# A change to a kernel

A Trainium2 kernel in raw Bass. Each change is traced through the code before it is run; then its result is given, and at the end why.

## The inputs

From the reference program:

~~~python
D_MODEL = 1024
BATCH = 1
SEQ = 256
DEPTH = 2
N_MIXERS = 2
SSM_EXPAND = 2
D_INNER = SSM_EXPAND * D_MODEL
HEAD_DIM = 64
N_SSM_HEADS = D_INNER // HEAD_DIM
N_GROUPS = 4
HEADS_PER_GROUP = N_SSM_HEADS // N_GROUPS
D_STATE = 128
SSM_CONV = 4
CONV_DIM = D_INNER + 2 * N_GROUPS * D_STATE
IN_PROJ_DIM = 2 * D_INNER + 2 * N_GROUPS * D_STATE + N_SSM_HEADS
CHUNK = 128
CF_KERNEL = 31
N_MEM = 256
XA_HEADS = 4
XA_HEAD_DIM = D_MODEL // XA_HEADS
D_FF = 2816
FFN_CONV = 3
EPS = 1e-6
_first_inputs = first_inputs
_narrow_inputs = first_inputs
PLE_DIM = 256
D_FF_2 = 4 * D_MODEL
NORM_EPS = 1e-6
ROPE_THETA = 500000.0
ROPE_FRACTION = 4
Q_BLOCK = 128
SB_HEADS = 8
SB_HEAD_DIM = 64
DIFF_HEADS = 4
DIFF_HEAD_DIM = 64
DIFF_V_DIM = 2 * DIFF_HEAD_DIM
SB_WIDTH = SB_HEADS * SB_HEAD_DIM
DIFF_QK_WIDTH = DIFF_HEADS * 2 * DIFF_HEAD_DIM
DIFF_V_WIDTH = DIFF_HEADS * DIFF_V_DIM
EVEN_IN_WIDTH = 3 * SB_WIDTH + 2 * DIFF_QK_WIDTH + DIFF_V_WIDTH
MOBA_HEADS = 16
MOBA_BLOCK = 256
def setup_inputs(seed=0):
    out = dict(first_inputs(seed))
    for name, value in second_inputs(seed + 1).items():
        if name != "x":
            out[name + "_2"] = value
    for name, value in third_inputs(seed + 2).items():
        if name != "x":
            out[name + "_3"] = value
    return out
def setup_inputs(seed=0):
    import zlib
    import numpy as np
    out = dict(_drawn_inputs(seed))
    spreads = {}
    factors = {'diff_lam_q1_2': 3.185,
     'diff_lam_k1_2': 2.752,
     'diff_lam_q2_2': 4.681,
     'diff_lam_k2_2': 3.238,
     'ple_norm_2': 2.827,
     'attn_norm_w_3': 4.043,
     'hg_lower_bound_3': 3.491,
     'hg_out_norm_w_3': 5.549,
     'mla_q_norm_w_3': 8.0,
     'mla_kv_norm_w_3': 8.0,
     'ffn_norm_w_3': 3.725,
     'router_group_b_3': 31.192,
     'router_expert_b_3': 8.0,
     'final_norm_w_3': 7.839}
    for name, (base, spread) in spreads.items():
        noise = np.random.default_rng([zlib.crc32(name.encode()), seed]).standard_normal(out[name].shape)
        drawn = base * np.exp(spread * noise) if base else spread * noise
        out[name] = __import__('jax').numpy.asarray(drawn.astype(out[name].dtype))
    for name, factor in factors.items():
        out[name] = (out[name] * factor).astype(out[name].dtype)
    return out
~~~

## The kernel

This version passes the check below. Parts that the changes do not touch are left out, as marked.

~~~python
import math
from contextlib import ExitStack
import numpy as np
import concourse.bass as bass
from concourse import mybir
F32 = mybir.dt.float32
I32 = mybir.dt.int32
ACT = mybir.ActivationFunctionType
ALU = mybir.AluOpType
AX = mybir.AxisListType
P = 128
T = 256
D = 1024
# ... lines 14 to 16 left out
MOE_DOUBLES, HELD = 6, 10
UNIT = 8 * T
# ... lines 19 to 22 left out
NEXP = 64
# ... lines 24 to 46 left out
def whole(*names):
# ... lines 48 to 90 left out
DENSE_UNITS = _unit
EXPERT_UNITS = 6
# ... lines 93 to 106 left out
CON = {"ident": 0, "ones": 128, "upto": 256, "from": 384, "cmask": 512, "iota": 896, "eps": 960, "order": 961, "late": 969, "share": 1033}
# ... lines 108 to 123 left out
        self.eng, self.sem, self.n = eng, sem, 0
# ... lines 125 to 150 left out
def program(nc, io):
    with ExitStack() as ctx:
        def sb(name, shape, dt=F32):
            return ctx.enter_context(nc.sbuf_tensor(name, shape, dt))
        W = sb("weight_ring", [P, SLOTS, 8, T])
        X = sb("residual", [P, DC, T])
        H = sb("normed_residual", [P, DC, T])
        XG = sb("gained_residual", [P, DC, T])
        A = sb("arena", [P, ARENA, T])
        VT = sb("vectors", [P, NVEC])
        CT = sb("constants", [P, NCON])
# ... lines 162 to 167 left out
        PB = [ctx.enter_context(nc.psum_tensor(f"bank{b}", [P, 512], F32)) for b in range(8)]
        sem = {n: ctx.enter_context(nc.semaphore(n)) for n in SEMS}
# ... lines 170 to 174 left out
        ident = CT[:, CON["ident"]:CON["ident"] + P]
# ... lines 176 to 196 left out
        def wait_pair(eng, name, p):
# ... lines 198 to 201 left out
            else:
                eng.wait_ge(sem["unit_used"], units_done(name, p))
            return bank_of(name, p)
        def half_pe(pe, name, p, m, src, tokens=False, ready=None):
# ... lines 206 to 210 left out
            for kc in range(chunks):
# ... lines 212 to 219 left out
                if m == 1 and (kc % 8 == 7 or kc == chunks - 1):
                    mm.then_inc(sem["part_done"] if (name, p) in PART_AT else sem["unit_used"], 1)
# ... lines 222 to 225 left out
        def sweep_step_pe(pe, pairs, src, kc, first=0, last=7, arrival=True):
            for name, p in pairs:
# ... lines 228 to 236 left out
                if kc == last:
                    mm.then_inc(sem["unit_used"], 1)
# ... lines 239 to 254 left out
        def sums_pool(eng, own, name, base=SQ):
# ... lines 256 to 289 left out
        def gain_dve(dve, norm, p, gain, swept=None):
            if swept and p == 0:
                dve.wait_ge(sem["unit_used"], units_done(*swept))
# ... lines 293 to 310 left out
        def copy_pair_act(act, name, p, dst, func=ACT.Identity):
            b = wait_pair(act, name, p)
            nc.scalar.activation(dst, bank(b), func).then_inc(evac[b], 1)
# ... lines 314 to 343 left out
        def copy_out_act(act, name, base, func=ACT.Identity, tokens=0):
            for p in range(LIN[name][1]):
                dst = token_pair(base, p, tokens) if tokens else A[:, base + 2 * p:base + 2 * p + 2, :]
# ... lines 347 to 387 left out
        def pts_act(act, b, src, causal):
# ... lines 389 to 392 left out
            nc.scalar.activation(flat(PTS + 2 * (b % 2), 2)[:, 0:n], src[:, 0:n], ACT.Identity).then_inc(sem["pts_ready"], 1)
        def o_act(act, b, dst, src):
            act.wait_ge(sem["o_mm"], b + 1)
            nc.scalar.activation(dst, src, ACT.Identity).then_inc(sem["o_evac"], 1)
        def attend_act(act, heads, a0, b0, comps, causal, out):
            for i in range(heads + 2):
# ... lines 399 to 403 left out
                if i >= 2:
                    dst, src = out(i - 2, PB[2 + (b0 + i - 2) % 2])
# ... lines 406 to 486 left out
        def rope_pool(pool, own, k, temp):
            r, dst = 12 + k, mla_rope[k]
# ... lines 489 to 500 left out
        def load_pool(pool, dst, src):
            pool.dma_start(dst, src).then_inc(sem["aux_in"], 16)
# ... lines 503 to 666 left out
            ins.then_inc(sem["conv_base"], 1)
        def silu_act(act, k):
            wait_x(act, k)
            nc.scalar.activation(x_pair(k), x_pair(k), ACT.Silu).then_inc(sem["xbc_ready"], 1)
        def ssm_slot_act(act, s):
            if s in CR_AT:
# ... lines 673 to 681 left out
                if i % 4 == 0:
# ... lines 683 to 685 left out
                    nc.scalar.activation(flat(STATE + 2 * (g % 2), 2), PB[6][:, :], ACT.Identity).then_inc(sem["st_ready"], 1)
# ... lines 687 to 703 left out
        def ssm_act(act, own):
# ... lines 705 to 725 left out
            for s in range(SLOTS1):
                ssm_slot_act(act, s)
                if s == CB_AT:
                    act.wait_ge(sem["cb_mm"], 3)
                    nc.scalar.activation(flat(BTOK, 2), PB[2][:, :], ACT.Identity).then_inc(sem["btok_ready"], 1)
        def x_conv_dve(dve, own, k):
            p = SSM_X[k]
            dve.wait_ge(sem["conv_base"], k + 1)
# ... lines 734 to 845 left out
        def ssm_pool(pool, own):
# ... lines 847 to 851 left out
            wait_load(pool, "rows")
# ... lines 853 to 1008 left out
        XK, XV = {0: 0, 1: 76}, {0: 8, 1: 48}
# ... lines 1010 to 1071 left out
        def memory_copy_act(act, name, p):
            l = int(name[-1])
            dst = token_pair(XV[l], p, D) if name.startswith("xa_v") else A[:, XK[l] + 2 * p:XK[l] + 2 * p + 2, :]
# ... lines 1075 to 1118 left out
        FF, UG, UV = 0, 22, 26
# ... lines 1120 to 1172 left out
        def seventh_pe(out, left, right, c, opened, closed):
            for k in range(c):
                mm = nc.tensor.matmul(out, left[:, k], right[:, k], start=(opened and k == 0), stop=(closed and k == c - 1),
                                      skip_group_check=True)
            return mm
        def ffn_block_pe(pe, l, n):
# ... lines 1179 to 1181 left out
            if name == "ffn_in":
                first, last, src, at, mix = True, True, H, 0, h_mixed
            else:
                first, last, src, at, mix = g == 0, g == 2, A, FF + 8 * g, lambda k: ffn_mixed(l, g, k)
# ... lines 1186 to 1203 left out
            seventh_pe(b0[:, 384:512], ffn_sums(l, n, 3), src[:, at + c:at + 2 * c, hi], c, False,
                       last).then_inc(sem["unit_used"], 1)
        def ffn_sums_dve(dve, own, l, n):
# ... lines 1207 to 1209 left out
            if n >= 2:
                dve.wait_ge(sem["unit_used"], ffn_unit(l, n - 2) + 1)
# ... lines 1212 to 1227 left out
        def ffn_out_dve(dve, own, l, n):
# ... lines 1229 to 1234 left out
            dve.wait_ge(sem["unit_used"], ffn_unit(l, n) + 1)
# ... lines 1236 to 1284 left out
        def ffn_act(act, own, l):
# ... lines 1286 to 1306 left out
                    ins.then_inc(sem["conv_base"], 1)
# ... lines 1308 to 1315 left out
            if l == 0:
                act.wait_ge(sem["unit_used"], units_done("ffn_out0", 2))
                for k in range(CF_K):
                    ins = nc.scalar.activation(diag(k), ident, ACT.Identity, scale=vec("dw_w", k * 8 + PE_TILE))
                ins.then_inc(sem["conv_base"], 1)
# ... lines 1321 to 1329 left out
            dve.wait_ge(sem["conv_base"], CB0[l] + p + 1)
# ... lines 1331 to 1436 left out
            pe.wait_ge(sem["conv_base"], CB0[1])
# ... lines 1438 to 1461 left out
        def conf_act(act, own):
# ... lines 1463 to 1486 left out
            nc.scalar.activation(cvt(PE_TILE), PB[6][:, 0:T], ACT.Identity, bias=vec("dw_b", PE_TILE)).then_inc(sem["cv_base"], 1)
# ... lines 1488 to 1602 left out
        def stick_scores_pe(j):
            for lo, hi, k0, q0 in ((0, T, 0, 0), (T, 384, P, P)):
                for e in range(2):
                    rows = slice(64 * e, 64 * e + 64)
# ... lines 1607 to 1652 left out
        def stick_out_act(act, j):
            act.wait_ge(sem["so_mm"], j + 2)
            nc.scalar.activation(A[:, EO + j // 2, :], PB[7][:, 0:T], ACT.Identity).then_inc(sem["so_evac"], 2)
# ... lines 1656 to 1658 left out
        EVEN_SRC = {"ab_bq": BQ, "ab_bk": BK, "ab_bv": BV, "ab_aq": AQ, "ab_ak": AK, "ab_av": AV}
# ... lines 1660 to 1674 left out
        def even_slot_pe(pe, s):
            v = flat(BV, 4).rearrange("p (m n) -> p m n", m=2)
            if s in DIFF_S[::2]:
# ... lines 1678 to 1684 left out
                for lo, hi, q, k in ((0, P, 0, P), (P, 384, P, T)):
                    for c in range(2):
                        rows = slice(64 * c, 64 * c + 64)
# ... lines 1688 to 1788 left out
        def even_copy_act(act, i):
            name, p, tokens = even_pair(i)
            base = EVEN_SRC[name]
# ... lines 1792 to 1858 left out
        MOBA_SRC = {"mb_q": MQ, "mb_k": MK, "mb_v": MVT}
# ... lines 1860 to 1869 left out
        def moba_slot_pe(pe, s):
# ... lines 1871 to 1873 left out
            if h is not None and h % 2 == 0:
# ... lines 1875 to 1877 left out
                for lo, hi, q, k in ((0, P, 0, P), (P, 384, P, T)):
                    for e in range(2):
                        rows = slice(64 * e, 64 * e + 64)
# ... lines 1881 to 1916 left out
        def moba_copy_act(act, name, p):
            base = MOBA_SRC[name]
            copy_pair_act(act, name, p, token_pair(base, p, D) if name == "mb_v" else A[:, base + 2 * p:base + 2 * p + 2, :])
        def moba_slot_act(act, s):
# ... lines 1921 to 1924 left out
            if h is not None and h % 2:
                act.wait_ge(sem["o_mm"], B0["moba"] + h + 1)
                nc.scalar.activation(A[:, MO + h // 2, :], PB[7][:, 0:T], ACT.Identity).then_inc(sem["o_evac"], 2)
# ... lines 1928 to 2022 left out
        def product_pe(out, left, right, opened, closed):
            for c in range(4):
                mm = nc.tensor.matmul(out, left[:, c], right[:, c], start=(opened and c == 0), stop=(closed and c == 3),
                                      skip_group_check=True)
            return mm
        def block_pe(pe, l, k):
            u, q, first, last = block_unit(l, k), block_pair(k), opens(k), closes(k)
            w = W[:, u % SLOTS]
            b0, b1 = PB[4 + 2 * (q % 2)], PB[5 + 2 * (q % 2)]
            if k < FF1_BLOCKS:
                src, mix_of, base = H, mixed_h, 0
            else:
                g = (k - FF1_BLOCKS) % 4
                src, mix_of, base = A, (lambda n: mixed(g, n)), 8 * g
# ... lines 2037 to 2050 left out
            product_pe(b0[:, 256:384], summed(k, 1), mix_of(1), False, last)
            product_pe(b1[:, 256:384], summed(k, 2), mix_of(2), False, last)
            product_pe(b0[:, 384:512], summed(k, 3), src[:, base + 4:base + 8, hi], False, last).then_inc(sem["unit_used"], 1)
        def block_sums_dve(dve, own, l, k):
# ... lines 2055 to 2057 left out
            if k >= 2:
                dve.wait_ge(sem["unit_used"], block_unit(l, k - 2) + 1)
# ... lines 2060 to 2065 left out
        def mix_early_dve(own, src, base, mix_of):
            own(nc.vector.tensor_tensor(mix_of(0), src[:, base:base + 4, hi], src[:, base:base + 4, lo], ALU.subtract))
            own.wait()
            own(nc.vector.tensor_tensor(mix_of(2), src[:, base + 4:base + 8, hi], src[:, base:base + 4, hi], ALU.subtract))
        def mix_late_dve(own, src, base, mix_of):
            own(nc.vector.tensor_tensor(mix_of(1), src[:, base + 4:base + 8, hi], mix_of(0), ALU.subtract))
            own.wait()
            nc.vector.tensor_tensor(mix_of(3), src[:, base + 4:base + 8, lo], mix_of(1),
                                    ALU.subtract).then_inc(sem["block_ready"], 1)
        def block_out_dve(dve, own, l, k, out):
            q = block_pair(k)
            b0, b1 = PB[4 + 2 * (q % 2)], PB[5 + 2 * (q % 2)]
            dve.wait_ge(sem["unit_used"], block_unit(l, k) + 1)
# ... lines 2079 to 2090 left out
        def mlp_pe(pe, l):
            sweep_pe(pe, f"mlp{l}", whole(f"ff1_{l}")[0:MLP_SWEEP], 4)
# ... lines 2093 to 2097 left out
        def mlp_act(act, own, l):
            std_act(act, f"mlp{l}")
            for p in range(16):
# ... lines 2101 to 2103 left out
                elif p < MLP_WHOLE:
# ... lines 2105 to 2117 left out
        def mlp_dve(dve, own, l):
# ... lines 2119 to 2129 left out
            for k in range(BLOCKS):
# ... lines 2131 to 2145 left out
                elif closes(k):
# ... lines 2147 to 2157 left out
        def ple_pe(pe, l):
            wait_load(pe, "p1")
            linear_pe(pe, f"proj{l}", tiles(PIN + 2 * l))
            sweep_pe(pe, f"ple{l}", whole(f"gate{l}")[0:2], 2)
# ... lines 2162 to 2220 left out
        def sides(base, half, m, side):
            v = flat(base + 4 * half, 4).rearrange("p (b s m) -> p b s m", s=2, m=m)
# ... lines 2223 to 2282 left out
        def mla_slot_pe(pe, s):
# ... lines 2284 to 2286 left out
            if h is not None:
# ... lines 2288 to 2293 left out
                rows = slice(64 * (h % 2), 64 * (h % 2) + 64)
                out = PB[4 + a % 2]
                for lo, hi, q, k in ((0, P, 0, P), (P, 384, P, T)):
                    nc.tensor.matmul(out[:, lo:hi], A[:, QN + h, q:q + P], A[:, KN + h, 0:k], start=True, stop=False)
                    mm = nc.tensor.matmul(out[:, lo:hi], A[rows, QR + h // 2, q:q + P], A[rows, LAT + 5, 0:k], start=False,
# ... lines 2299 to 2301 left out
            if h is not None:
# ... lines 2303 to 2306 left out
            if h is not None:
# ... lines 2308 to 2338 left out
        def b3_sums(n, k):
            base = ((53, 61), (24, 16))[n >= 4][n % 2]
            return flat(base + 2 * k, 2).rearrange("p (c m) -> p c m", c=4)
# ... lines 2342 to 2348 left out
        def b3_block_pe(pe, n):
# ... lines 2350 to 2366 left out
            seventh_pe(b0[:, 384:512], b3_sums(n, 3), src[:, at + 4:at + 8, hi], 4, False, True).then_inc(sem["unit_used"], 1)
# ... lines 2368 to 2372 left out
        def b3_sums_dve(dve, own, n):
# ... lines 2374 to 2376 left out
            if n >= 2:
                dve.wait_ge(sem["unit_used"], unit_of(*B3_UNITS[n - 2], 0) + 1)
# ... lines 2379 to 2384 left out
        def b3_out_dve(dve, own, n):
# ... lines 2386 to 2390 left out
            dve.wait_ge(sem["unit_used"], unit_of(*B3_UNITS[n], 0) + 1)
# ... lines 2392 to 2411 left out
        def block3_pe(pe):
            sweep_pe(pe, "b3_in", whole("hf"), 2, second_stats_pe)
# ... lines 2414 to 2456 left out
        def slot3_act(act, s):
# ... lines 2458 to 2472 left out
            if 7 <= s < SLOTS3 and s % 2 == 0:
# ... lines 2474 to 2476 left out
                elif s < 23:
                    copy_pair_act(act, "hg", p, A[:, HG + 2 * p:HG + 2 * p + 2, :], ACT.Silu)
                elif s < 31:
                    copy_pair_act(act, "ga", p, A[:, GA + 2 * p:GA + 2 * p + 2, :], ACT.Sigmoid)
                elif s < 39:
                    copy_pair_act(act, "gb", p, A[:, GB + 2 * p:GB + 2 * p + 2, :], ACT.Sigmoid)
            h = mla_head(s - 2)
            if h is not None:
                pts_act(act, B0["mla"] + h, PB[6], True)
            h = mla_head(s - 3)
            if h is not None:
                o_act(act, B0["mla"] + h, A[:, QN + h, :], PB[7][:, 0:T])
            h = mla_head(s)
            if h is not None:
# ... lines 2491 to 2495 left out
            if s == HO_AT:
                for q in range(4):
                    act.wait_ge(sem["ho_mm"], q + 1)
                    nc.scalar.activation(flat(HQ + 2 * q, 2), PB[4 + q][:, :], ACT.Identity).then_inc(sem["ho_evac"], 1)
# ... lines 2500 to 2554 left out
        def level_take_dve(dve, j):
# ... lines 2556 to 2559 left out
            else:
                if i > 1:
                    dve.wait_ge(sem["lev_taken"], j - 1)
                mask = (masks[:, i - 1, :] if i < LEVELS - 1 else ident).unsqueeze(1).broadcast_to([P, 2, P])
# ... lines 2564 to 2571 left out
        def slot3_dve(dve, own, s):
# ... lines 2573 to 2586 left out
            if h is not None:
                weights_dve(dve, own, A0["mla"] + h, 1, True)
            h = mla_head(s)
            if h is not None:
# ... lines 2591 to 2690 left out
        def block3_pool(pool, own):
# ... lines 2692 to 2705 left out
            pool.wait_ge(sem["unit_used"], units_done("hg", 3))
# ... lines 2707 to 2730 left out
        EPAD = NEXP + 4
        WTE = A[:, 7, 0:2 * EPAD].rearrange("p (c e) -> p c e", c=2)
        RANK = A[:, 24, 0:2 * EPAD].rearrange("p (c e) -> p c e", c=2)
        WIDE_SEL = NEXP + BLOCKS_MOE + 1
        SEL = tmp(2, WIDE_SEL)
        RANKED = SEL[:, :, 0:NEXP + BLOCKS_MOE]
        RANK2, TR2 = tmp(NEXP), tmp(BLOCKS_MOE)
        TR = SEL[:, :, NEXP + BLOCKS_MOE]
# ... lines 2739 to 2747 left out
        def route_pair_pe(pe, p):
# ... lines 2749 to 2751 left out
            for t in (2 * p, 2 * p + 1):
                for c in range(2):
                    mm = nc.tensor.matmul(PB[7][:, 72 * c:72 * c + 72], XG[:, t, c * P:c * P + P], WR[:, t, :],
                                          start=(t == 0 and c == 0), stop=(t == 7), skip_group_check=True)
# ... lines 2756 to 2759 left out
            for c in range(2):
                for t in (2 * p, 2 * p + 1):
                    mm = nc.tensor.transpose(PB[4 + p % 2][:, T * c + P * (t % 2):T * c + P * (t % 2) + P],
                                             XG[:, t, c * P:c * P + P], ident)
            mm.then_inc(sem["htok_mm"], 1)
        def htok_act(act, p):
            act.wait_ge(sem["htok_mm"], p + 1)
            nc.scalar.activation(HTOK[:, :, T * p:T * p + T], bank(4 + p % 2), ACT.Identity).then_inc(sem["htok_ready"], 1)
        def token_stats_pe(pe, first, last):
            for t in range(first, last):
                for c in range(2):
                    mm = nc.tensor.matmul(PB[6][:, c:c + 1], A[:, SQF + t, c * P:c * P + P], ones[:, 0:1],
                                          start=(t == 0 and c == 0), stop=(t == 7), skip_group_check=True)
            return mm
        def seed_pe(pe, b):
            nc.tensor.matmul(PB[4 + b][:, :], ident, X[:, 2 * b:2 * b + 2, :], start=True, stop=True)
# ... lines 2776 to 2784 left out
        def per_expert(dst, c, of):
            return nc.vector.tensor_tensor(dst.rearrange("p (g e) -> p g e", g=8),
                                           GOH[:, c, :].unsqueeze(2).broadcast_to([P, 8, 8]),
                                           of[:, c, :].unsqueeze(1).broadcast_to([P, 8, 8]), ALU.mult)
        def router_dve(dve, own):
# ... lines 2790 to 2800 left out
            for c in range(2):
                own(nc.vector.tensor_reduce(SEL[:, c, NEXP:NEXP + BLOCKS_MOE], GOH[:, c, :].rearrange("p (b g) -> p b g", g=2),
# ... lines 2803 to 2820 left out
            for c in range(2):
                ins = per_expert(SEL[:, c, 0:NEXP], c, WE2)
# ... lines 2823 to 2836 left out
        def weights_of_dve(dve, own):
# ... lines 2838 to 2852 left out
            for c in range(2):
                own(per_expert(WTE[:, c, 0:NEXP], c, WE))
            own.wait()
        PAIR_UNITS = 2 * EXPERT_UNITS
        PAIRS = NEXP // 2
        def ring_double(k):
            at = (DENSE_UNITS + k) % SLOTS
# ... lines 2860 to 2865 left out
        PERIOD = math.lcm(HELD, MOE_DOUBLES) // MOE_DOUBLES
        def free_slot(k):
            at = (DENSE_UNITS + k) % SLOTS
            return arrived[at], 16 * len(range(at, DENSE_UNITS, SLOTS))
        OWN_SIGNAL = {0: 0, 1: 1, 2: 2, 4: 3}
        SLOT_SIGNAL = {3: 0, 5: 2, 6: 4, 7: 6, 8: 1, 9: 3}
        def buffer_arrived(b):
            return (arrived_moe[OWN_SIGNAL[b]], 16) if b in OWN_SIGNAL else free_slot(SLOT_SIGNAL[b])
        def wait_double(pe, n, i):
            b, full = n % HELD, (32 if n % HELD == HELD - 1 else 16)
            signal, base = buffer_arrived(b)
            pe.wait_ge(signal, full * (PERIOD * MOE_DOUBLES // HELD) * i + (base + full * (n // HELD + 1)))
        def expert_unit(n, e):
            b = n % HELD
            unit = FREED[e] if b == HELD - 1 else BUFFERS[b][:, e]
            return unit.rearrange("p (k n) -> p k n", k=4)
        def up_double(w, half):
# ... lines 2883 to 2888 stand in the diff
            pe.wait_ge(sem["sq_pair"], SQ_AT["ffn3"] + 4)
            pe.wait_ge(sem["xg_ready"], 4 * GAIN["ffn3"] + 4)
            token_stats_pe(pe, 6, 8).then_inc(sem["pre_stat"], 1)
            route_pair_pe(pe, 3)
            pe.wait_ge(sem["pre_std"], PRE["ffn3"] + 1)
            seed_pe(pe, 2)
            pe.wait_ge(sem["htok_ready"], 4)
# ... lines 2896 to 2898 left out
            n = NEXP + BLOCKS_MOE
# ... lines 2900 to 2902 left out
            for cols, weight in ((slice(0, NEXP), ones), (slice(NEXP, n), share)):
# ... lines 2904 to 2914 left out
            final_stats_pe(pe, 4).then_inc(sem["pre_stat"], 1)
        def final_stats_pe(pe, first):
            for t in range(first, first + 4):
                if t % 2 == 0:
                    pe.wait_ge(sem["sq_pair"], SQ_AT["final3"] + t // 2 + 1)
                mm = nc.tensor.matmul(PB[0][:, 0:T], ones, H[:, t, :], start=(t == 0), stop=(t == 7))
            return mm
        def final_squares_act(act, first):
            for b in range(first, first + 2):
                act.wait_ge(sem["moe_out"], b + 1)
                nc.scalar.activation(H[:, 2 * b:2 * b + 2, :], bank(4 + b), ACT.Square).then_inc(sem["sq_pair"], 1)
        def moe_act(act, own):
# ... lines 2927 to 2939 left out
            final_squares_act(act, 2)
            act.wait_ge(sem["pre_stat"], PRE["final3"] + 1)
            nc.scalar.activation(STD[:, :], PB[0][:, 0:T], ACT.Sqrt, scale=1.0 / D, bias=eps).then_inc(sem["pre_std"], 1)
        def moe_dve(dve, own):
# ... lines 2944 to 2954 left out
                    own(nc.vector.tensor_scalar(XG[:, t, :], PB[4 + b][:, t % 2 * T:t % 2 * T + T], vec("final3", t), None,
                                                ALU.mult))
            dve.wait_ge(sem["pre_std"], PRE["final3"] + 1)
            own(nc.vector.reciprocal(R[:, :], STD[:, :]))
            own.wait()
            for b in range(4):
# ... lines 2961 to 2976 stand in the diff
                    pe.drain().then_inc(sem["ua_mm"] if w == 0 else sem["ug_mm"], 1)
# ... lines 2978 to 2988 stand in the diff
                                                  start=(k == 0), stop=(k == 3))
                            if e == 1 and j == 1 and c == 1 and k >= 1:
                                mm.then_inc(sem["unit_used"], 1)
                    pe.drain().then_inc(sem["dn_mm"], 1)
        def dense_pe(pe):
            pe.wait_ge(sem["gsel_ready"], 2)
            for k in range(8):
                for c in range(2):
                    mm = nc.tensor.transpose(PB[k // 2][:, (k % 2) * T + c * P:(k % 2) * T + c * P + P],
                                             HTOK[:, c, k * P:k * P + P], ident)
                if k % 2:
                    mm.then_inc(sem["gather_mm"], 1)
            pe.wait_ge(sem["xc_ready"], 4)
            with pe.Fori(0, PAIRS // PERIOD) as i:
# ... lines 3003 to 3009 stand in the diff
                    mm = nc.tensor.transpose(PB[k // 2][:, (k % 2) * T + c * P:(k % 2) * T + c * P + P],
                                             acc[:, c, k * P:k * P + P], ident)
                if k % 2:
                    mm.then_inc(sem["tr_mm"], 1)
            for b in range(4):
                pe.wait_ge(sem["x_done"], b + 1)
                nc.tensor.matmul(PB[4 + b][:, :], ident, X[:, 2 * b:2 * b + 2, :], start=True, stop=True).then_inc(sem["moe_out"], 1)
            final_stats_pe(pe, 0)
        def dense_act(act):
            for p in range(4):
                act.wait_ge(sem["gather_mm"], p + 1)
                nc.scalar.activation(A[:, HD + 2 * p:HD + 2 * p + 2, :], bank(p), ACT.Identity).then_inc(sem["xc_ready"], 1)
            with act.Fori(0, NEXP // 2) as i:
# ... lines 3023 to 3027 left out
            final_squares_act(act, 0)
        def dense_dve(dve):
# ... lines 3030 to 3036 left out
            with dve.Fori(0, NEXP // 2) as i:
# ... lines 3038 to 3057 left out
        GWSEL = A[:, 11, :].rearrange("p (c s) -> p c s", c=2)
        GATHERED = flat(12, 4).rearrange("p (k s) -> p k s", k=8)
        YEX = flat(25, 4)
        SPREAD = A[:, 29, :]
        CSILU, CHID = flat(34, 2), flat(8, 2)
        HIDT = flat(32, 2).rearrange("p (k s) -> p k s", k=4)
# ... lines 3064 to 3067 left out
        PER_BLOCK = PAIRS // BLOCKS_MOE
        def block_before(i):
            return i // PER_BLOCK if i == 1 or i and i % PER_BLOCK == 0 else None
        GSEL_STEP, GATHER_STEP, XC_STEP = {("pair", 0): 1}, {("pair", 0): 2}, {("pair", 0): 2}
        for i in range(1, PAIRS):
            if block_before(i) is not None:
                GSEL_STEP["block", block_before(i)] = len(GSEL_STEP) + 1
                at, xc = max(GATHER_STEP.values()), max(XC_STEP.values())
                GATHER_STEP["block", block_before(i)] = at + 2
                XC_STEP["ranks", block_before(i)] = xc + 1
                XC_STEP["block", block_before(i)] = xc + 3
# ... lines 3079 to 3102 left out
                mm.then_inc(sem["gather_mm"], 1)
        def gather_pe(pe, i):
            if block_before(i) is not None:
                pe.wait_ge(sem["xc_ready"], XC_STEP["block", block_before(i)])
            pe.wait_ge(sem["gsel_ready"], GSEL_STEP["pair", i])
            for k in range(8):
                mm = nc.tensor.matmul(PB[k // 4][:, k % 4 * PAIR:(k % 4 + 1) * PAIR], sorted_rows(k), GSEL[:, 0, :],
# ... lines 3110 to 3196 stand in the diff
                    ins = nc.vector.tensor_scalar(GSEL[:, c, e * SLOTN:e * SLOTN + SLOTN], slots, RANK[:, c, e:e + 1],
                                                  TR[:, c:c + 1], ALU.is_equal, ALU.mult)
            ins.then_inc(sem["gsel_ready"], 1)
        def select_block_dve(b):
            for c in range(2):
                for half, numbers in enumerate((slots, late_slots)):
                    ins = nc.vector.tensor_scalar(BLOCK_SEL[:, c, half * SLOTN:half * SLOTN + SLOTN], numbers,
                                                  RANK[:, c, NEXP + b:NEXP + b + 1], None, ALU.is_equal)
# ... lines 3205 to 3211 left out
        def block_ranks_dve(dve, own, b):
            n = NEXP // BLOCKS_MOE
# ... lines 3214 to 3224 left out
        def weigh_dve(i):
            for e in range(2):
                for c in range(2):
                    ins = nc.vector.tensor_scalar(GWSEL[:, c, e * SLOTN:e * SLOTN + SLOTN], slots,
                                                  RANK[:, c, 2 * i + e:2 * i + e + 1], WTE[:, c, 2 * i + e:2 * i + e + 1],
                                                  ALU.is_equal, ALU.mult)
            ins.then_inc(sem["gwsel_ready"], 1)
# ... lines 3232 to 3234 left out
                nc.vector.tensor_copy(flat(12 + 2 * half, 2), PB[half][:, :]).then_inc(sem["xc_ready"], 1)
        def select_after_dve(i):
            if i >= PAIRS:
                return
            if block_before(i) is not None:
                select_block_dve(block_before(i))
            else:
# ... lines 3242 to 3248 stand in the diff
            dve.wait_ge(sem["spread_mm"], i + 1)
            weigh_dve(i + 1)
            b = block_before(i + 1)
            if b is not None:
                block_ranks_dve(dve, own, b)
                select_dve(i + 1)
                sorted_dve(dve, b)
            gathered_dve(dve, i + 1)
            select_after_dve(i + 2)
        def compact_dve(dve, own):
            nc.vector.memset(YEX, 0.0).then_inc(sem["y_out"], 2)
            nc.vector.memset(SPREAD, 0.0).then_inc(sem["spread_ready"], 1)
# ... lines 3261 to 3263 left out
            for i in range(PAIRS):
# ... lines 3265 to 3267 left out
        def _(sp):
            def load(u, slot):
                dst = W[:, slot].rearrange("p a b -> p (a b)")
                sp.dma_start(dst, io["stream"][u]).then_inc(arrived[slot], 16)
# ... lines 3272 to 3286 left out
            with sp.Fori(0, DENSE_UNITS // SLOTS - 1) as i:
                for s in range(SLOTS):
                    sp.wait_ge(sem["unit_used"], SLOTS * i + s + 1)
                    dst = W[:, s].rearrange("p a b -> p (a b)")
                    sp.dma_start(dst, io["stream"][bass.ds(SLOTS * i + (SLOTS + s), 1)].rearrange("u p n -> (u p) n")
                                 ).then_inc(arrived[s], 16)
            for s in range(DENSE_UNITS % SLOTS):
                u = DENSE_UNITS // SLOTS * SLOTS + s
                sp.wait_ge(sem["unit_used"], u - SLOTS + 1)
# ... lines 3296 to 3302 left out
            for b in range(HELD):
                if b == 1:
                    sp.wait_ge(sem["ho_mm"], 4)
                    sp.wait_ge(sem["unit_used"], units_done("brb", 3))
                if b in (3, 5, 6, 7):
                    sp.wait_ge(sem["unit_used"], DENSE_UNITS - SLOTS + 2 * ((3, 5, 6, 7).index(b) + 1))
# ... lines 3309 to 3313 left out
            DOUBLES = PAIRS * MOE_DOUBLES
            with sp.Fori(0, DOUBLES // HELD - 1) as i:
                for b in range(HELD):
                    sp.wait_ge(sem["unit_used"], 2 * HELD * i + (DENSE_UNITS + 2 * b + 2))
                    load_double(b, io["experts"][bass.ds(HELD * i + (HELD + b), 1)].rearrange("u p n -> (u p) n"))
            for b in range(DOUBLES % HELD):
                n = DOUBLES // HELD * HELD + b
                sp.wait_ge(sem["unit_used"], DENSE_UNITS + 2 * (n - HELD) + 2)
                if n < DOUBLES - 1:
                    load_double(b, io["experts"][n])
                else:
                    for half, signal in enumerate((buffer_arrived(b)[0], free_slot(5)[0])):
                        sp.dma_start(BUFFERS[b][:, :, UNIT // 2 * half:UNIT // 2 * half + UNIT // 2],
                                     io["experts"][n].rearrange("p (e n) -> p e n", e=2)[:, :, UNIT // 2 * half:UNIT // 2 * half + UNIT // 2]
                                     ).then_inc(signal, 16)
# ... lines 3329 to 3415 left out
def stream(inp):
# ... lines 3417 to 3456 left out
    ex = out[DENSE_UNITS:].reshape(NEXP // 2, 2 * EXPERT_UNITS, P, UNIT)
    for e in range(NEXP):
        for k, w in enumerate((inp["expert_w1_3"][0, e], inp["expert_w3_3"][0, e])):
            halves = w.reshape(2, 4, P, EFF).transpose(0, 2, 1, 3).reshape(2, P, UNIT)
            for half in range(2):
                ex[e // 2, 4 * half + 2 * k + e % 2] = halves[half]
        w2 = inp["expert_w2_3"][0, e].reshape(4, P, 2, 512).transpose(2, 1, 0, 3).reshape(2, P, UNIT)
# ... lines 3464 to 3469 stand in the diff
def kernel(**inputs):
    import concourse.bacc as bacc
    from concourse.bass_utils import run_bass_kernel_spmd as run
    inp = {k: np.asarray(v) for k, v in inputs.items()}
    con, strict, levels, freq = constants()
    rows = lambda a: np.broadcast_to(np.asarray(a).reshape(1, -1), (P, np.asarray(a).size))
    lam = np.zeros((P, 16), np.float32)
    for k, n in enumerate(("diff_lam_q1_2", "diff_lam_k1_2", "diff_lam_q2_2", "diff_lam_k2_2")):
        lam[0:64, 4 * k:4 * k + 4] = inp[n][0].T
    vecs = [
# ... lines 3480 to 3487 left out
        rows(inp["ssm_dt_bias"]), rows(inp["ssm_A_log"]), freq,
# ... lines 3489 to 3492 left out
    arrays = {
        "x": feature_major(inp["x"][0]), "mem": feature_major(inp["mem"][0]),
        "vec": np.concatenate(vecs, 1).astype(np.float32), "con": con, "strict": strict, "levels": levels,
        "wdt": wdt, "router": np.concatenate([wr.reshape(P, -1), rows(rb)], 1),
# ... lines 3497 to 3504 left out
    for k, v in arrays.items():
        io[k] = nc.dram_tensor(f"in_{k}", v.shape, mybir.dt.from_np(v.dtype), kind="ExternalInput").ap()
    io["rows"] = nc.dram_tensor("rows", (2, 32, P), F32, kind="Internal").ap()
    io["out"] = nc.dram_tensor("out_0", (P, DC, T), F32, kind="ExternalOutput").ap()
# ... lines 3509 to 3512 left out
~~~

## The check

Each version is built for the chip and then run in the instruction-level simulator with its race detector on. The run must end, and the outputs must be finite and agree with the reference within bounds. A version can fail by a data race, a semaphore race, a deadlock, NaN or inf, wrong values, a read of memory that it has not written, or a refusal by the build. The simulator fills memory that was never written with NaN and refuses most reads of bytes that still belong to an earlier tile.

## Change 1, to the kernel above

~~~diff
--- before.py
+++ after.py
@@ -2883,6 +2883,12 @@
             return 2 * half + w
         def down_double(j):
             return 4 + j
+        def double_of(i, d):
+            if i == PAIRS - 2 and d == down_double(1):
+                return MOE_DOUBLES * PAIRS - 3
+            if i == PAIRS - 1 and d < down_double(0):
+                return MOE_DOUBLES * i + d - 1
+            return MOE_DOUBLES * i + d
         def moe_pe(pe):
             pe.wait_ge(sem["sq_sum"], SUMS["ffn3"] + 1)
             token_stats_pe(pe, 0, 2)
@@ -2961,16 +2967,20 @@
                 x = XG[:, 2 * b:2 * b + 2, :]
                 nc.vector.tensor_tensor(x, x, R[:, :].unsqueeze(1).broadcast_to([P, 2, T]), ALU.mult).then_inc(sem["out_ready"], 1)
         hd = tiles(HD)
-        def dense_pair_pe(pe, i, q, last=False):
+        def dense_pair_pe(pe, i, q, rest=False):
+            last = rest and q == PAIRS % PERIOD - 1
+            def double(d):
+                whole = PAIRS - PAIRS % PERIOD
+                return double_of(whole + q, d) - MOE_DOUBLES * whole if rest else MOE_DOUBLES * q + d
             for e in range(2):
                 pe.wait_ge(sem["up_taken"], 4 * PERIOD * i + (4 * q + 2 * e + 1))
                 for w in range(2):
                     for half in range(2):
-                        wait_double(pe, MOE_DOUBLES * q + up_double(w, half), i)
+                        wait_double(pe, double(up_double(w, half)), i)
                     for m in range(4):
                         o = PB[2 * w + m // 2][:, m % 2 * T:m % 2 * T + T]
                         for k in range(8):
-                            tile = expert_unit(MOE_DOUBLES * q + up_double(w, k // 4), e)
+                            tile = expert_unit(double(up_double(w, k // 4)), e)
                             mm = nc.tensor.matmul(o, tile[:, k % 4, m * P:m * P + P], hd(k), start=(k == 0), stop=(k == 7))
                             if w == 1 and m == 3 and (k == 7 if e == 0 else k >= 4):
                                 mm.then_inc(sem["unit_used"], 1 if e == 0 else 2)
@@ -2978,11 +2988,11 @@
                 pe.wait_ge(sem["up_taken"], 4 * PERIOD * i + (4 * q + 2 * e + 3))
                 pe.wait_ge(sem["dn_taken"], 8 * PERIOD * i + (8 * q + 4 * e + 1))
                 for j in range(2):
-                    wait_double(pe, MOE_DOUBLES * q + down_double(j), i)
+                    wait_double(pe, double(down_double(j)), i)
                     if last and j == 1:
                         signal, base = free_slot(5)
                         pe.wait_ge(signal, base + 16)
-                    w2 = expert_unit(MOE_DOUBLES * q + down_double(j), e)
+                    w2 = expert_unit(double(down_double(j)), e)
                     for c in range(2):
                         for k in range(4):
                             mm = nc.tensor.matmul(PB[4 + 2 * j + c][:, :], A[:, HID + k, c * P:c * P + P], w2[:, k, :],
@@ -3003,7 +3013,7 @@
                 for q in range(PERIOD):
                     dense_pair_pe(pe, i, q)
             for q in range(PAIRS % PERIOD):
-                dense_pair_pe(pe, PAIRS // PERIOD, q, q == PAIRS % PERIOD - 1)
+                dense_pair_pe(pe, PAIRS // PERIOD, q, True)
             pe.wait_ge(sem["dn_taken"], 4 * NEXP + 1)
             for k in range(8):
                 for c in range(2):
@@ -3110,87 +3120,122 @@
                                       start=True, stop=True)
                 if k % 4 == 3:
                     mm.then_inc(sem["gather_mm"], 1)
+        LAST_SPREAD = A[:, 12, :]
         def scatter_pe(pe, first=0, stop=8, last=False):
             for d in range(first, stop):
                 mm = nc.tensor.matmul(PB[4 + d // 2][:, d % 2 * T:d % 2 * T + T], YEX[:, d * P:d * P + P],
-                                      SPREAD, start=False, stop=True, skip_group_check=True)
+                                      LAST_SPREAD if last else SPREAD, start=False, stop=True, skip_group_check=True)
                 if last and d % 2:
                     mm.then_inc(sem["moe_out"], 1)
-        def down_pe(pe, i, j, last):
-            wait_double(pe, MOE_DOUBLES * i + down_double(j), 0)
-            for k in range(4):
-                if last and j == 1 and k == 2:
-                    signal, base = free_slot(5)
-                    pe.wait_ge(signal, base + 16)
+        def down_pe(pe, i, j, rows_of=range(4)):
+            n = double_of(i, down_double(j))
+            if rows_of[0] == 0:
+                wait_double(pe, n, 0)
+            else:
+                signal, base = free_slot(5)
+                pe.wait_ge(signal, base + 16)
+            for k in rows_of:
                 for e in range(2):
-                    tile = expert_unit(MOE_DOUBLES * i + down_double(j), e)
                     rows = slice(e * SLOTN, e * SLOTN + SLOTN)
-                    mm = nc.tensor.matmul(PB[3 - j][rows, :], HIDT[:, k, rows], tile[:, k, :], start=(k == 0), stop=(k == 3))
+                    mm = nc.tensor.matmul(PB[3 - j][rows, :], HIDT[:, k, rows], expert_unit(n, e)[:, k, :], start=(k == 0),
+                                          stop=(k == 3))
                     if k == 3:
                         mm.then_inc(sem["unit_used"], 1)
-        def compact_pair_pe(pe, i):
-            last = i == PAIRS - 1
+        def up_pe(pe, i):
             pe.wait_ge(sem["xc_ready"], XC_STEP["pair", i])
             for half in range(2):
                 for w in range(2):
-                    wait_double(pe, MOE_DOUBLES * i + up_double(w, half), 0)
+                    n = double_of(i, up_double(w, half))
+                    wait_double(pe, n, 0)
                     for k in range(4):
                         for e in range(2):
-                            tile = expert_unit(MOE_DOUBLES * i + up_double(w, half), e)
                             rows = slice(e * SLOTN, e * SLOTN + SLOTN)
-                            mm = nc.tensor.matmul(PB[w][rows, :], GATHERED[:, 4 * half + k, rows], tile[:, k, :],
+                            mm = nc.tensor.matmul(PB[w][rows, :], GATHERED[:, 4 * half + k, rows], expert_unit(n, e)[:, k, :],
                                                   start=(half == 0 and k == 0), stop=(half == 1 and k == 3))
                             if k == 3:
                                 mm.then_inc(sem["unit_used"], 1)
+        def turn_pe(pe, i, hidden, spread):
+            pe.wait_ge(sem["hid_ready"], i + 1)
+            for k in range(4):
+                mm = nc.tensor.transpose(hidden[:, k * P:k * P + P], CHID[:, k * P:k * P + P], ident)
+            mm.then_inc(sem["hidt_mm"], 1)
+            pe.wait_ge(sem["gwsel_ready"], i + 1)
+            for c in range(2):
+                mm = nc.tensor.transpose(spread[:, c * P:c * P + P], GWSEL[:, c, :], ident)
+            mm.then_inc(sem["spread_mm"], 1)
+        def compact_pair_pe(pe, i):
+            up_pe(pe, i)
             pe.wait_ge(sem["y_out"], 2 * i + 2)
             pe.wait_ge(sem["spread_ready"], i + 1)
             scatter_pe(pe)
-            pe.wait_ge(sem["hid_ready"], i + 1)
-            for k in range(4):
-                mm = nc.tensor.transpose(PB[2][:, k * P:k * P + P], CHID[:, k * P:k * P + P], ident)
-            mm.then_inc(sem["hidt_mm"], 1)
-            pe.wait_ge(sem["gwsel_ready"], i + 1)
-            for c in range(2):
-                mm = nc.tensor.transpose(PB[3][:, c * P:c * P + P], GWSEL[:, c, :], ident)
-            mm.then_inc(sem["spread_mm"], 1)
-            sorts = not last and block_before(i + 1) is not None
+            turn_pe(pe, i, PB[2], PB[3])
+            sorts = block_before(i + 1) is not None
             if sorts:
                 sort_block_pe(pe, block_before(i + 1))
-            elif not last:
+            else:
                 gather_pe(pe, i + 1)
             pe.wait_ge(sem["hidt_ready"], i + 1)
             pe.wait_ge(sem["spread_ready"], i + 2)
-            for j in range(2):
-                down_pe(pe, i, j, last)
-                if last:
-                    if j == 1:
-                        final_stats_pe(pe, 0)
-                    pe.wait_ge(sem["y_out"], NEXP + 1 + j)
-                    scatter_pe(pe, 4 * j, 4 * j + 4, True)
+            down_pe(pe, i, 0)
+            if i < PAIRS - 2:
+                down_pe(pe, i, 1)
             if sorts:
                 gather_pe(pe, i + 1)
+        def last_pair_pe(pe):
+            i = PAIRS - 1
+            up_pe(pe, i)
+            pe.wait_ge(sem["y_out"], NEXP - 1)
+            scatter_pe(pe, 0, 4)
+            down_pe(pe, i - 1, 1)
+            turn_pe(pe, i, PB[0], PB[1])
+            pe.wait_ge(sem["y_out"], NEXP)
+            scatter_pe(pe, 4, 8)
+            pe.wait_ge(sem["hidt_ready"], i + 1)
+            pe.wait_ge(sem["spread_ready"], i + 2)
+            down_pe(pe, i, 0)
+            down_pe(pe, i, 1, range(0, 2))
+            pe.wait_ge(sem["y_out"], NEXP + 1)
+            scatter_pe(pe, 0, 4, True)
+            down_pe(pe, i, 1, range(2, 4))
+            final_stats_pe(pe, 0)
+            pe.wait_ge(sem["y_out"], NEXP + 2)
+            scatter_pe(pe, 4, 8, True)
         def compact_pe(pe):
             gather_first_pe(pe)
-            for i in range(PAIRS):
+            for i in range(PAIRS - 1):
                 compact_pair_pe(pe, i)
-        def compact_pair_act(act, i, last=False):
-            used = PAIR_UNITS * i + DENSE_UNITS
-            act.wait_ge(sem["unit_used"], used + 6)
+            last_pair_pe(pe)
+        def silu_act(act, used):
+            act.wait_ge(sem["unit_used"], used)
             nc.scalar.activation(CSILU, PB[0][:, :], ACT.Silu).then_inc(sem["silu_ready"], 1)
+        def turned_act(act, i, hidden, spread, dst):
             act.wait_ge(sem["hidt_mm"], i + 1)
-            nc.scalar.activation(HIDT.rearrange("p k s -> p (k s)"), PB[2][:, :],
+            nc.scalar.activation(HIDT.rearrange("p k s -> p (k s)"), hidden[:, :],
                                  ACT.Identity).then_inc(sem["hidt_ready"], 1)
             act.wait_ge(sem["spread_mm"], i + 1)
-            nc.scalar.activation(SPREAD, PB[3][:, 0:T], ACT.Identity).then_inc(sem["spread_ready"], 1)
-            for j in range(2):
-                act.wait_ge(sem["unit_used"], used + 10 + 2 * j)
-                nc.scalar.activation(YEX[:, 512 * j:512 * j + 512], PB[3 - j][:, :],
-                                     ACT.Identity).then_inc(sem["y_out"], 1)
-                if last and j == 0:
-                    final_squares_act(act, 0)
+            nc.scalar.activation(dst, spread[:, 0:T], ACT.Identity).then_inc(sem["spread_ready"], 1)
+        def y_act(act, j, used):
+            act.wait_ge(sem["unit_used"], used)
+            nc.scalar.activation(YEX[:, 512 * j:512 * j + 512], PB[3 - j][:, :], ACT.Identity).then_inc(sem["y_out"], 1)
+        def compact_pair_act(act, i):
+            used = PAIR_UNITS * i + DENSE_UNITS
+            silu_act(act, used + 6)
+            turned_act(act, i, PB[2], PB[3], SPREAD)
+            y_act(act, 0, used + 10)
+            if i < PAIRS - 2:
+                y_act(act, 1, used + 12)
+        def last_pair_act(act):
+            used = PAIR_UNITS * (PAIRS - 1) + DENSE_UNITS - 2
+            silu_act(act, used + 6)
+            y_act(act, 1, used + 10)
+            turned_act(act, PAIRS - 1, PB[0], PB[1], LAST_SPREAD)
+            y_act(act, 0, used + 12)
+            final_squares_act(act, 0)
+            y_act(act, 1, used + 14)
         def compact_act(act):
-            for i in range(PAIRS):
-                compact_pair_act(act, i, i == PAIRS - 1)
+            for i in range(PAIRS - 1):
+                compact_pair_act(act, i)
+            last_pair_act(act)
         def select_first_dve():
             for e in range(2):
                 for c in range(2):
@@ -3242,7 +3287,7 @@
                 select_dve(i)
         def compact_pair_dve(dve, own, i):
             dve.wait_ge(sem["silu_ready"], i + 1)
-            dve.wait_ge(sem["unit_used"], PAIR_UNITS * i + (DENSE_UNITS + 8))
+            dve.wait_ge(sem["unit_used"], PAIR_UNITS * i + (DENSE_UNITS + (6 if i == PAIRS - 1 else 8)))
             nc.vector.tensor_tensor(CHID, PB[1][:, :], CSILU, ALU.mult).then_inc(sem["hid_ready"], 1)
             if i == PAIRS - 1:
                 return
@@ -3464,6 +3509,8 @@
         for j in range(2):
             ex[e // 2, 8 + 2 * j + e % 2] = w2[j]
     doubles = out[DENSE_UNITS:].reshape(-1, 2, P, UNIT).transpose(0, 2, 1, 3).reshape(-1, P, 2 * UNIT)
+    n = len(doubles)
+    doubles = doubles[[*range(n - 7), *range(n - 6, n - 2), n - 7, n - 2, n - 1]]
     return out[:DENSE_UNITS], doubles
 def feature_major(a):
     return np.ascontiguousarray(a.reshape(T, -1, P).transpose(2, 1, 0))
~~~

### Trace

1. The hunks in order.
- `double_of(i, d)`: maps pair and double to a stream position. PAIRS is 32 and MOE_DOUBLES 6, so there are 192 doubles.
- `dense_pair_pe`: index through `double`; `last` is now derived from `rest`; the remainder call passes `True`.
- `scatter_pe`: the last scatter reads `LAST_SPREAD`, which is `A[:, 12, :]`.
- `down_pe`: takes `rows_of`, and the second-half wait moves to its start.
- `up_pe`, `turn_pe`, `compact_pair_pe`, `last_pair_pe`: the second down of pair 30 moves into pair 31; pair 31 turns through PB[0] and PB[1].
- ACT: matching split into `silu_act`, `turned_act`, `y_act`, `last_pair_act`.
- DVE: the last CHID wait drops from +8 to +6.
- `stream`: doubles reordered at the tail.

2. Stream order. With n = 192 the index list is 0..184, then 186..189, then 185, then 190, 191. Thus position 185 holds old 186, 186 holds 187, 187 holds 188, 188 holds 189, 189 holds 185, and 190 and 191 stay. Pair 30 covers old 180..185, and its down 1 is old 185. `double_of(30, 5)` = 192-3 = 189, which agrees. Pair 31 with d = 0..3 gives 186+d-1 = 185..188, which agrees. Pair 31 with d = 4, 5 gives 190, 191. All agree.

3. Dense remainder. PERIOD = lcm(10,6)/6 = 5, so PAIRS % PERIOD = 2 and `whole` = 30. For q = 0, d = 5: 189-180 = 9. For q = 1: d = 0..3 gives 5..8, d = 4, 5 gives 10, 11. In `wait_double(pe, n, i)` with i = 6 and n = 9: n % HELD is 9, full is 32, and the total is base + 32*(3*6) + 32*1, which is fill 19 of buffer 9. Position 189 is buffer 9, fill 18 counted from 0, so 19 fills. This agrees. Does the dense path free buffers in stream order, though?

4. Dense unit_used order. Each pair posts 12: for e = 0, one on k = 7 of w = 1, m = 3; for e = 1, four increments of two; then the downs add k >= 1 at e = 1, j = 1, c = 1, three of them. That gives 1+8+3 = 12. SP refills position n when unit_used reaches DENSE_UNITS+2*(n-10)+2. The final wait is n = 191, needing 181 doubles, that is position 180 freed, up to 2*181 = 362 = 360+2, within pair 30. Positions 181..191 need no refill. Pair 30 has reached 360 at its start, and its ups are positions 180..183. So position 189 is loaded when position 179 is freed, at 360, which is before pair 30. Position 190 needs position 180 freed (362), and 191 needs position 181 (364). The early dense increment of 1 gives 361 after e = 0. The e = 1 increments at k = 4 on give 363, 365. None of these is tied to a down of pair 30, so the reorder leaves the freeing of 180 and 181 as before.

5. Could the dense path deadlock on position 189? It waits for 179, posted by pair 29. This closes.

6. Compact path: unit_used sequence. Each double posts 2. Pair 30 ups post 8 (360 to 368), down 0 posts 2 (370). Pair 31 ups use 185..188 and post 8 (378), down(30,1) posts 2 (380), down(31,0) 2 (382), down(31,1) 2 (384). Consumption is in stream order, so refills stay valid: each buffer is freed in the order of loading.

7. ACT thresholds in pair 31: `used` = 12*31 + DENSE_UNITS - 2, that is 370. `silu_act(used+6)` = 376. Which doubles have posted by then? Ups run half 0 w 0, half 0 w 1, half 1 w 0, half 1 w 1; after three, w = 0 is complete at 376. Good. DVE waits 372+6 = 378, the w = 1 completion. `y_act(1, used+10)` = 380, down(30,1). `y_act(0, used+12)` = 382. `y_act(1, used+14)` = 384. All agree. For pair 30, silu waits 366, CHID 368, y_act 0 waits 370. These agree.

8. y_out counts. The memset adds 2, and each pair adds 2. `compact_pair_pe` at i = 30 waits 62, met after pair 29. Pair 30 y_act 0 gives 63; `last_pair_pe` waits NEXP-1 = 63 before `scatter_pe(pe, 0, 4)`, which reads YEX columns 0..511, the j = 0 half. Then y_act(1) gives 64, waited on by scatter 4..8. y_act 0 gives 65 and y_act 1 gives 66, waited on as NEXP+1 and NEXP+2. These agree.

9. YEX overwrite. `y_act(act, 0, used+12)` overwrites columns 0..511, which scatter 0..4 of pair 30 reads. Wait 382 follows that scatter on PE, and MATMULs complete in program order. `y_act(1, ...)` at 384 likewise follows scatter 4..8. At pair 31's `y_act(1, used+10)` columns 512.. were read by pair 29's scatter in compact_pair_pe(30), earlier on PE. Good.

10. SPREAD. Pair 30's SPREAD is written by ACT in `turned_act(30)`, spread_ready 32. Does PE wait for it before pair 31's scatter? In compact_pair_pe(30) PE waits spread_ready 32 before down. Good. Pair 31 writes LAST_SPREAD, so scatter 4..8 still reads the old SPREAD. spread_ready 33 is waited on as i+2 = 33. Good.

11. LAST_SPREAD is arena tile 12. `GATHERED = flat(12, 4)` uses tiles 12..15 as [P, 8, 128], the last written by `gathered_dve(31)` and read by up_pe(31). The ACT write follows spread_mm 32, posted by PE after the ups. The DVE write of GATHERED is xc_ready-ordered before those ups through PE. Good. Tile shape is [P, T]; `spread[:, 0:T]` is 256. CHID is `flat(8,2)` and HIDT 32..33, with no overlap.

12. HIDT. Pair 31's `turned_act` overwrites HIDT; down(30,1) reads HIDT with pair 30's data. It is issued before `turn_pe(31)`, and ACT waits on hidt_mm 32, which comes after. Good. CHID(31) by DVE overwrites CHID read by turn_pe(30); silu_ready 32 or unit_used 378 come after that on PE. CSILU(31) by ACT overwrites what DVE read for CHID(30): ACT passed hidt_mm 31, which followed hid_ready 31. Good.

13. PSUM banks. Ups write PB[0], PB[1]; down j writes PB[3-j]: j = 0 is PB[3], j = 1 is PB[2]. In pair 31, ups into PB[0] and PB[1]: gather_pe(31) used those and xc_ready covers the evacuation. down(30,1) writes PB[2], which ACT read for HIDT(30); hidt_ready 31 was waited on. down(30,0) wrote PB[3] after spread_ready. turn_pe(31) writes PB[0], read by silu, and PB[1], read by DVE; hid_ready 32 is DVE's completion and DVE waited silu_ready 32. Both covered.

14. down(31,0) writes PB[3], read by y_act 0 of pair 30; y_out 63 was waited on. down(31,1) writes PB[2], read by y_act(1) of pair 30; y_out 64 was waited on. `final_stats_pe` writes PB[0][:, 0:T], with HIDT's read of PB[0] covered by hidt_ready 32. Good.

15. Order of ACT and PE in the tail. ACT: silu, y 1, turned, y 0, squares, y 1. PE: ups, scatter, down(30,1), turn, wait y_out 64, scatter, wait hidt/spread, downs, wait 65, last scatter 0..4 (moe_out 1, 2), rows 2..3, `final_stats_pe(pe, 0)` waiting sq_pair +1, +2, then wait y_out 66. Squares wait moe_out 1, 2, posted before. The final y_act 1 waits 384, posted by the row 2..3 down before final_stats. No cycle appears.

16. sq squares read bank 4 and 5 while PE writes bank 2, PB[0], then 6 and 7. Separate banks. Squares write H[:, 0:4], and the buffers in H, if any, are not printed; the old code wrote H when down j = 1 had the same double still in use, after y_out NEXP+1. The definition of BUFFERS is left out. Previously `final_squares_act(act, 0)` ran after scatter of half 0, which PE issued after down j = 0 but before down j = 1? Old PE order was down 0, wait y_out, scatter 0..4, down 1, so the squares ran beside down 1 there too. What is live beside them is only position 191, buffer 1, as before.

17. Second-half wait. Position 191 is b = 1, split in two by `io["experts"][n]` over columns `UNIT // 2`: half 0 (k = 0, 1) signals buffer_arrived(1), half 1 signals free_slot(5). `down_pe` with rows range(0,2) uses wait_double(191); rows 2,4 waits free_slot(5) base+16. `rows_of[0] == 0` holds for range(4). Accumulation into PB[2] spans an interleaved `scatter_pe` into PB[4], PB[5]: a different bank, so its bits stay. start at k = 0, stop at k = 3.

18. SLOT_SIGNAL: does another buffer use free_slot(5)? Values are 0,2,4,6,1,3, so 5 is free. Buffer 9 uses full 32, two DMAs on free_slot(3), and wait_double(189) = base + 32*19, its last fill; both must land.

19. Does the DVE wait of 378 hold for other DVE work? DVE returns at PAIRS-1, so `gathered_dve(31)` runs in pair 30. Its waits concern the step of pair 30: `spread_mm` 31 and `gather_mm`, still posted. Were any omitted waits on unit_used to assume down(30,1) done? Lines 3232 to 3241 are partly left out; `gathered_dve` copies follow gather_mm, which PE posts before down. For `weigh_dve(31)`, GWSEL is read by turn_pe(30), covered by spread_mm 31.

20. `silu_act` is defined already: `def silu_act(act, k)` inside `program`, at line about 667, is the SSM helper calling `wait_x` and posting xbc_ready. The new `def silu_act(act, used)` has the same indentation, in the same enclosing function. A closure resolves the name when called, so if SSM bodies run after all definitions, the SSM call gets the new function. The printed Block callbacks (`def _(sp)`) stand at the end, after these definitions, and `ssm_act(act, own)` is a function called from such a callback. Hence a call `silu_act(act, k)` there runs the compact version: it waits unit_used >= k, a small number, then writes CSILU from PB[0] and posts silu_ready, never xbc_ready.

21. Is the old helper called? Its call sites are in omitted lines (ssm_slot_act or ssm_act), but it is the only printed post of xbc_ready and a helper would not be kept unused. With it replaced, any wait on xbc_ready in the SSM part, for example by PE consuming x_pair, is never met. Before that, ACT reads PB[0] with only a small unit_used wait, concurrently with PE writing bank 0; this could be a race, but the simulator may report the stall or the race first. Arena tiles 34 and 35 are also overwritten by CSILU in the SSM phase.

22. Weighing. The tail rearrangement closes at every count. The one fault is the shadowed `silu_act`: xbc_ready loses its increments, so consumers of the convolved x wait for ever, certain on every schedule. A race on PB[0] or on the arena is possible earlier, and ranks second. The forecast is a hang.

Verdict before the run: it deadlocks (chance of passing: 4 in 100).

### Result

The version failed with a data race.

~~~text
RaceCondition: Single-core race (core 0)
WRITE(arena) without proper synchronization with prior op WRITE(arena) which is DVE instruction #27, but this WRITE is only synchronized with DVE instructions through #16.
Prior Instruction I-14938 : DVE TensorScalarPtr wait:S[conv_base]>=2 out=[dt.float32@arena_set+8705:[[29696, 128], [1, 255]]] in=[dt.float32@arena_set+22016:[[29696, 128], [1, 255]], dt.float32@vectors_set+162:[[1097, 128], [1, 1]], dt.float32@arena_set+8705:[[29696, 128], [1, 255]]] op0=AluOpType.mult reverse0=False op1=AluOpType.add reverse1=False apply_transpose=False is_tensor_scalar_addr=False is_scalar_tensor_tensor=True is_tensor_tensor_scan=False negate_second_output=False  update:S[own_dve]++1
Current Instruction I-12851 : ACT Activation wait:S[unit_used]>=0 out=[dt.float32@arena_set+8704:[[29696, 128], [1, 512]]] in=[dt.float32@bank0_set:[[512, 128], [1, 512]], 0, 1, 0] func=ActivationFunctionType.Silu  update:S[silu_ready]++1
~~~

## Trying a fix

Steps 20 and 21 found this fault. ACT instruction I-12851 waits `unit_used` >= 0, reads bank0 and posts `silu_ready`: the body of the new `silu_act(act, used)`, called with k = 0 by the SSM code. Its 512 columns from arena offset 8704, tile 34, cross the convolution's DVE write at 8705, instruction #27. Renaming the new helper restores the old one.

~~~diff
--- before.py
+++ after.py
@@ -3206,5 +3206,5 @@
                 compact_pair_pe(pe, i)
             last_pair_pe(pe)
-        def silu_act(act, used):
+        def gate_silu_act(act, used):
             act.wait_ge(sem["unit_used"], used)
             nc.scalar.activation(CSILU, PB[0][:, :], ACT.Silu).then_inc(sem["silu_ready"], 1)
@@ -3220,5 +3220,5 @@
         def compact_pair_act(act, i):
             used = PAIR_UNITS * i + DENSE_UNITS
-            silu_act(act, used + 6)
+            gate_silu_act(act, used + 6)
             turned_act(act, i, PB[2], PB[3], SPREAD)
             y_act(act, 0, used + 10)
@@ -3227,5 +3227,5 @@
         def last_pair_act(act):
             used = PAIR_UNITS * (PAIRS - 1) + DENSE_UNITS - 2
-            silu_act(act, used + 6)
+            gate_silu_act(act, used + 6)
             y_act(act, 1, used + 10)
             turned_act(act, PAIRS - 1, PB[0], PB[1], LAST_SPREAD)
~~~

The SSM call again reaches the helper with `wait_x` and `xbc_ready`, while both compact callers use `gate_silu_act`. The counts of pairs 30 and 31 close at 376, 378, 380, 382 and 384. What remains is the tail the race hid: the reordered doubles, `LAST_SPREAD` in tile 12, and squares written to `H` beside the last down. Left-out buffer definitions or another shadowed name could still bring a second fault, but a pass is more likely. Chance of passing: 83 in 100.

The patched version passed the check.

The run confirms that the rename cures the race, and that the tail the race hid passes as one whole; the patched version was not run on a chip. It gives up nothing of the change. The printed code shows no other place to mend. The SSM call site is in left-out lines: that it reached the new body is read from the message, whose ACT instruction waits for `unit_used` >= 0, reads bank0 and posts `silu_ready`. The forecast's counts are offsets from `DENSE_UNITS` and belong to `last_pair_act` and pair 31's CHID wait; pair 30 waits at 366, 368 and 370.

## Why change 1 failed

Two writes to the same bytes by different engines must be ordered, which is the rule the message applies. Before the change a single printed function had that name, and its `wait_x(act, k)` came before an in-place write on `x_pair(k)`.

A chip would be harmed: the Trainium skill's architecture page states that engines run independently and that unsynchronised access to the same memory is a real hazard. Here the SSM data is also never put through Silu.

The trace in hindsight. Steps 20 and 21 reached the cause. Step 22 misranked it: "A race on PB[0] or on the arena is possible earlier, and ranks second." It called the hang certain on every schedule and the race only possible. A hang needs a consumer of xbc_ready to reach its wait, and no wait on xbc_ready is printed. The unordered write is met as soon as the replaced ACT instruction is checked. Step 21 noted that tiles 34 and 35 are overwritten in the SSM phase, but never asked what orders that write. The printed new body has only `act.wait_ge(sem["unit_used"], used)` in place of `wait_x(act, k)`, with an argument far too small to order it behind the convolution on DVE.

No run reached the hang from the lost xbc_ready posts: the failing one stopped at the race, and the patched version has the old helper back.

Step 4 also miscounts. Position 191 needs `2 * (n - HELD) + 2` = 364, counted from `DENSE_UNITS`, which is position 181 freed and 182 doubles used, not 181 doubles and 362. The step's own later figure of 364 is right. Its "Positions 181..191 need no refill" is false for 181: position 191 is loaded into the buffer that position 181 frees, so only the buffers of 182..191 are not refilled.

To carry over. When a change adds a nested helper to a large enclosing function, search that function for the same name, then list the waits and increments lost by old callers. If a lost wait guarded a write, rank the race above the stall that missing increments would cause later.
